# A change to a kernel

A Trainium2 kernel in raw Bass. Each change is traced through the code before it is run; then its result is given, and at the end why.

## The inputs

From the reference program:

~~~python
D_MODEL = 1024
BATCH = 1
SEQ = 256
DEPTH = 1
MLSTM_HEADS = 4
MLSTM_HEAD_DIM = D_MODEL // 8
MLSTM_WIDTH = MLSTM_HEADS * MLSTM_HEAD_DIM
HGRN_HEADS = 4
HGRN_HEAD_DIM = D_MODEL // 8
HGRN_WIDTH = HGRN_HEADS * HGRN_HEAD_DIM
MIX_WIDTH = MLSTM_WIDTH + HGRN_WIDTH
CONV_WIDTH = 4
MLSTM_CHUNK = 64
HGRN_CHUNK = 16
D_FF = ((8 * D_MODEL // 3 + 255) // 256) * 256
FFN_RESIDUAL_WEIGHT = 0.5
EPS = 1e-6
N_MOD = 9
M_NEG = -1e30
PROJ_SPLITS = [MLSTM_WIDTH, MLSTM_WIDTH, MLSTM_WIDTH, MLSTM_WIDTH, 2 * MLSTM_HEADS,
               HGRN_WIDTH, HGRN_WIDTH, HGRN_WIDTH, HGRN_WIDTH]
PROJ_WIDTH = sum(PROJ_SPLITS)
PROJ_IDX = list(np.cumsum(PROJ_SPLITS)[:-1])
CHUNK = 64
Q_BLOCK = 128
FOX_HEADS = 8
FOX_HEAD_DIM = 64
FOX_WIDTH = FOX_HEADS * FOX_HEAD_DIM
RWKV_HEADS = 8
RWKV_HEAD_DIM = 64
RWKV_WIDTH = RWKV_HEADS * RWKV_HEAD_DIM
W_LORA = 64
A_LORA = 64
G_LORA = 128
GN_EPS = 64e-5
PEER_HEADS = 8
PEER_N_KEYS = 128
PEER_N_EXPERTS = PEER_N_KEYS * PEER_N_KEYS
def setup_inputs(seed=0):
    out = dict(first_inputs(seed))
    for name, value in second_inputs(seed + 1).items():
        if name != "x":
            out[name + "_2"] = value
    return out
def setup_inputs(seed=0):
    import zlib
    import numpy as np
    out = dict(_drawn_inputs(seed))
    spreads = {}
    factors = {'ffn1_pre_g': 3.673,
     'ffn1_post_g': 4.79,
     'mix_post_g': 2.893,
     'mlstm_conv_b': 8.0,
     'mlstm_norm_g': 3.788,
     'hgrn_norm_g': 3.726,
     'ffn2_pre_g': 4.123,
     'ffn2_post_g': 5.045,
     'fox_f_bias_2': 35.128,
     'rwkv_w2_2': 8.0,
     'rwkv_k_k_2': 44.794,
     'rwkv_k_a_2': 4.348,
     'rwkv_ln_g_2': 5.377,
     'rwkv_ln_b_2': 45.225,
     'ln1_b_2': 3.945,
     'ln2_b_2': 5.685}
    for name, (base, spread) in spreads.items():
        noise = np.random.default_rng([zlib.crc32(name.encode()), seed]).standard_normal(out[name].shape)
        drawn = base * np.exp(spread * noise) if base else spread * noise
        out[name] = __import__('jax').numpy.asarray(drawn.astype(out[name].dtype))
    for name, factor in factors.items():
        out[name] = (out[name] * factor).astype(out[name].dtype)
    return out
~~~

## The kernel

This version passes the check below. Parts that the changes do not touch are left out, as marked.

~~~python
from contextlib import ExitStack
import concourse.bass as bass
import numpy as np
from concourse import mybir
ALU = mybir.AluOpType
ACT = mybir.ActivationFunctionType
F32 = mybir.dt.float32
F32R = mybir.dt.float32r
FP16 = mybir.dt.float16
U32 = mybir.dt.uint32
AX_X = mybir.AxisListType.X
P = 128
S, D, F = 256, 1024, 2816
TT, KT, FT = S // P, D // P, F // P
# ... lines 15 to 31 left out
SLOTS, CHUNK = 4, 2048
# ... lines 33 to 55 left out
def constants():
# ... lines 57 to 60 left out
    for m in LEVELS:
        half = (t // m) % 2 == 1
# ... lines 63 to 76 left out
def pack(parts):
    at, where = 0, {}
    for name, a in parts.items():
        where[name] = (at, at + a.shape[1])
        at += a.shape[1]
    return np.ascontiguousarray(np.concatenate(list(parts.values()), axis=1)), where
# ... lines 83 to 89 left out
        self.banks, self.done, self.free = banks, done, free
        self.filled, self.emptied = Count(), Count()
# ... lines 92 to 126 left out
def program(nc, dram, out, where):
    ctx = ExitStack()
    with ctx:
        sems = {}
        stream = dram["stream"]
        def sem(name):
            if name not in sems:
                sems[name] = ctx.enter_context(nc.semaphore(name))
            return sems[name]
        def sb(name, shape, dt=F32):
# ... lines 137 to 148 left out
        arena1, arena2, arena3, arena4, arena5 = [arena(f"arena{i}") for i in range(1, 6)]
# ... lines 150 to 161 left out
        def col(name):
            a, b = where["cols"][name]
            return cols[:, a:b]
# ... lines 165 to 167 left out
        A = Banks(banks[:4], sem("act_bank_filled"), sem("act_bank_free"))
# ... lines 169 to 174 left out
        HALF = CHUNK // 2
        def halves(*places):
            return [arena[:, at:at + HALF] for arena, at in places]
# ... lines 178 to 188 left out
        own_at = {"mix": ((arena2, arena2_r, 3072), halves((arena2_r, 5120), (arena5_r, 5632))),
# ... lines 190 to 207 left out
        begun = sem("chunk_begun")
# ... lines 209 to 237 left out
        def top_chunk_act(act, gap=0):
# ... lines 239 to 241 left out
            act.wait_ge(begun, top_chunks.at(g - gap))
            top_chunks.n += 1
            weight_splits["act"].n += 1
            for half, top in enumerate(slot_of("act")):
                nc.scalar.copy(top, ring[:, g % SLOTS, half * HALF:(half + 1) * HALF]).then_inc(sem("weight_top_ready"), 1)
        def rest_chunk_dve(dve, parts=range(2)):
# ... lines 248 to 252 left out
            for i in parts:
                top = slot_of("dve")[i]
                half = slice(i * HALF, (i + 1) * HALF)
# ... lines 256 to 270 left out
        def own_top_act(act, tag):
            whole, _, tops = own_chunk(tag)
            act.wait_ge(sem(f"own_landed_{tag}"), 16)
            for i, top in enumerate(tops):
                nc.scalar.copy(top, whole[:, i * HALF:(i + 1) * HALF]).then_inc(sem(f"own_top_{tag}"), 1)
        def own_rest_pool(pool, tag):
            whole, rest, tops = own_chunk(tag)
            for i, top in enumerate(tops):
                half = slice(i * HALF, (i + 1) * HALF)
# ... lines 280 to 371 left out
        def layer_sum_dve(dve, t, n, first, need):
            at = slice(n * 512, (n + 1) * 512)
# ... lines 374 to 377 left out
            V.emptied.n += 1
# ... lines 379 to 382 left out
        def layer_out_dve(t, shift, tag):
            rstd = inverse_root_dve(t)
            for n in range(2):
                at = slice(n * 512, (n + 1) * 512)
# ... lines 387 to 391 left out
        def residual_halves_dve(dve, t, g, need, tag):
# ... lines 393 to 395 left out
            first = V.emptied.n - 2 * t
            for n in range(2):
                at = slice(n * 512, (n + 1) * 512)
                dve.wait_ge(V.done, first + need[t][n])
                V.emptied.n += 1
# ... lines 401 to 405 left out
        def busy_pe(pe, queue, n):
            c = queue.filled
            pe.wait_ge(queue.free, c.at(c.n + 1))
# ... lines 409 to 419 stand in the diff
                    bank = A.take(pe)
                    for j in range(4):
                        ins = pe.transpose(bank[:, j * P:(j + 1) * P], src[:, t, (k + j) * P:(k + j + 1) * P],
                                           ident)
                    ins.then_inc(A.done, 1)
            if WAITED[tag][2]:
                busy_pe(pe, V, WAITED[tag][2])
# ... lines 427 to 433 left out
        def turn_split_dve(dve, first_bank, parts=range(2 * TT)):
            for i in parts:
# ... lines 436 to 441 left out
        def moving_pe(pe, queue, k_tiles=KT, src=None):
            src = yT if src is None else src
            two = [queue.take(pe), queue.take(pe)]
            for c in range(0, k_tiles, 4):
                w = next_chunk(pe)[:, :].rearrange("p (k n) -> p k n", k=4)
                for t in range(TT):
                    for k in range(4):
                        ins = pe.matmul(two[t][:, :], src[:, c + k, t * P:(t + 1) * P], w[:, k, :],
                                        start=(c + k == 0), stop=(c + k == k_tiles - 1))
                        if t == 0 and k == 0:
                            ins.then_inc(begun, 1)
                    if c + k == k_tiles - 1:
                        ins.then_inc(queue.done, 1)
        def staying_pe(pe, queue, src=None):
# ... lines 456 to 458 left out
            for j in range(2):
                for k in range(KT):
                    ins = pe.matmul(bank[:, j * S:(j + 1) * S], w[:, k, j * P:(j + 1) * P], src[:, k, :],
                                    start=(k == 0), stop=(k == KT - 1))
                    if j == 0 and k == 0:
                        ins.then_inc(begun, 1)
            ins.then_inc(queue.done, 1)
        def moving_split_pe(pe, queue):
            two = [queue.take(pe), queue.take(pe)]
            for c in range(0, KT, 4):
                w = next_split_chunk(pe, 4)
                for t in range(TT):
                    for k in range(4):
                        first, last = three_passes(pe, two[t][:, :], (y_top[:, t, c + k, :], y_rest[:, t, c + k, :]), w[k],
                                                   c + k == 0, c + k == KT - 1)
                        if t == 0 and k == 0:
                            first.then_inc(begun, 1)
                    if c + k == KT - 1:
                        last.then_inc(queue.done, 1)
        def staying_split_pe(pe, queue):
            bank = queue.take(pe)
            w = next_split_chunk(pe, KT)
            for j in range(2):
                for k in range(KT):
# ... lines 483 to 485 left out
                    if j == 0 and k == 0:
                        first.then_inc(begun, 1)
            last.then_inc(queue.done, 1)
        def own_split_pe(pe, queue, tag):
# ... lines 490 to 496 left out
            for j in range(2):
                for k in range(KT):
                    if j == 0 and k == KT // 2:
                        pe.wait_ge(A.free, turned)
                    at = slice(j * P, (j + 1) * P)
# ... lines 502 to 505 left out
        def output_pe(pe, stage, tag):
# ... lines 507 to 516 left out
            for c in (0, 4):
                w = next_split_chunk(pe, 4)
                for t in range(TT):
                    pe.wait_ge(A.free, turned_at[tag] + 4 + 2 * t + c // 4 + 1)
                    first, last = part(w, 0, t, c)
                    if t == 0:
                        first.then_inc(begun, 1)
# ... lines 524 to 526 left out
            for t in range(TT):
                for c in (0, 4):
                    first, last = part(w[c // 4], 1, t, c)
                    if t == c // 4:
                        first.then_inc(begun, 1)
                    if c:
                        last.then_inc(V.done, 1)
        V_seen, V_end, chunk_at = {}, {}, {"ffn1": 2 * 4}
        silu_c = tiny[:, 0:KT * 32].rearrange("p (k n) -> p k n", k=KT)
# ... lines 536 to 547 stand in the diff
                pe.matmul(bank[0:32, :], ones_32, arena1[:, tile * 512:(tile + 1) * 512], start=True, stop=False)
            w = next_chunk(pe)[:, :].rearrange("p (k n) -> p k n", k=4)
            for k in range(4):
                ins = pe.matmul(bank[32 * k:32 * k + 32, :], silu_c[:, 4 * c + k, :], w[:, k, :],
                                start=(c == 0 and k > 0), stop=(c == 1))
                if k == 0:
                    ins.then_inc(begun, 1)
# ... lines 555 to 564 left out
        def ada_groups_pe(pe, tile, halves=(0, 1)):
            if 0 in halves:
                ada_groups_pe.bank = A.take(pe)
            bank = ada_groups_pe.bank
            for c in halves:
                w = next_chunk(pe)[:, :].rearrange("p (k n) -> p k n", k=4)
                for k in range(4):
                    ins = pe.matmul(bank[32 * k:32 * k + 32, :], silu_c[:, 4 * c + k, :], w[:, k, :],
                                    start=(c == 0), stop=(c == 1 and k > 0))
                    if k == 0:
                        ins.then_inc(begun, 1)
            if 1 not in halves:
                return
            pe.matmul(bank[0:32, :], ones_32, arena1[:, tile * 512:(tile + 1) * 512], start=False, stop=True
                      ).then_inc(A.done, 1)
        def ada_sum_pe(pe, tile, but=0):
            A.evacuated_but(pe, but)
            bank = A.take(pe)
            pe.matmul(bank[:, :], cst("ones"), partial(tile), start=True, stop=True).then_inc(A.done, 1)
        def ada_groups_act(act, tile):
            bank = A.get(act)
            nc.scalar.copy(partial(tile), bank[:, :]).then_inc(A.free, 1)
        def ada_sum_act(act, tile):
            bank = A.get(act)
            nc.scalar.activation(arena1[:, tile * 512:(tile + 1) * 512], bank[:, :], ACT.Copy, scale=1.0 / 32
                                 ).then_inc(A.free, 1)
# ... lines 591 to 621 left out
        def ada_act(act):
            act.wait_ge(sem("cols_in"), 16)
            nc.scalar.activation(col("c"), col("c"), ACT.Silu).then_inc(sem("silu_c"), 1)
# ... lines 625 to 639 left out
        def ada_dve(dve):
            v(nc.vector.memset(tiny[:, :], 1.0))
            dve.wait_ge(sem("silu_c"), 1)
# ... lines 643 to 646 left out
            for n, tile in enumerate(FIRST_ROWS[:2]):
                at = slice(n * 512, (n + 1) * 512)
                await_mark(dve, f"row{tile}")
# ... lines 650 to 653 left out
            for n in range(2):
                bank = V.get(dve)
                at = slice(n * 512, (n + 1) * 512)
# ... lines 657 to 677 left out
        def ada_behind_sums_pe(pe, where):
            for tile in BEHIND[where]:
                ada_sum_pe(pe, tile, but=1)
        def late_groups_act(act, where):
            A.through(act)
            ada_groups_act(act, BEHIND[where][1])
        def ada_behind_sums_act(act, where):
            for tile in BEHIND[where]:
                ada_sum_act(act, tile)
            mark(f"rows_behind_{where}", A.free, 4 + A.emptied.n)
        def ada_rest_dve(dve):
            await_mark(dve, "hosted_rows")
# ... lines 690 to 694 left out
        def late_gate_dve(dve, g, weight, gain, where):
            await_mark(dve, f"rows_behind_{where}")
            dve.wait_ge(sem("late_gains_in"), 16)
            v(nc.vector.scalar_tensor_tensor(mod[:, g, :], mod[:, g, :], weight, gains[:, gain, :], ALU.mult, ALU.mult))
# ... lines 699 to 705 stand in the diff
            if i not in ROW_BEHIND:
                return
            h = ROW_BEHIND.index(i)
            tile, c = HOSTED[h // 2], h % 2
            if h == 0:
                dve.wait_ge(sem("ada_b_in1"), 16)
            dve.wait_ge(row_landed[h % 2], 32 * (h // 2 + 1))
            for k in range(4):
                dve.wait_ge(sem("row_step"), 4 * h + k)
# ... lines 715 to 722 stand in the diff
            bank = A.get(act)
            nc.scalar.copy(row(tile), bank[:, :]).then_inc(A.free, 1)
        def top_of_tile_act(act, i):
            top_chunks.n = split_at[i]
            top_chunk_act(act, 1 if i == 1 else 0)
        def rest_of_tile_dve(dve, i):
            rest_chunks.n = split_at[i]
            rest_chunk_dve(dve)
        def first_tile_pe(pe, queue):
# ... lines 732 to 735 left out
            for half in range(2):
                if half == 0:
# ... lines 738 to 742 left out
                for j in range(2):
                    at = slice(j * P, (j + 1) * P)
                    for k in range(half * 4, half * 4 + 4):
                        first, last = three_passes(pe, bank[:, j * S:(j + 1) * S].rearrange("p (t s) -> p t s", t=TT),
                                                   (tops[half][:, k % 4, at], rest[:, k, at]),
                                                   (y_top[:, :, k, :], y_rest[:, :, k, :]), j == k == 0, j == 1 and k == KT - 1)
                        if j == k == 0:
                            first.then_inc(begun, 1)
            last.then_inc(queue.done, 1)
        def ffn_pe(pe, tag):
# ... lines 753 to 755 left out
            else:
                split_stage_behind_own("pe", "ffn")
                turn_pe(pe, yb, tag)
                ada_groups_pe(pe, BEHIND["mix"][1])
# ... lines 760 to 763 left out
            if tag == "ffn1":
                assert chunks.n == split_at[0]
# ... lines 766 to 789 left out
            for g in range(FT // 2 - 2):
                w = next_split_chunk(pe, 2)
                for t in range(TT):
# ... lines 793 to 795 left out
                    if t == 0:
                        first.then_inc(begun, 1)
# ... lines 798 to 800 left out
            for t in range(TT):
                for i in range(2):
                    first = down_part(last_two[i], FT // 2 - 2 + i, t)
                    if t == i:
                        first.then_inc(begun, 1)
# ... lines 806 to 820 left out
        def ffn_act(act, tag):
            if tag == "ffn2":
                turn_split_act(act, (1,))
                late_groups_act(act, "mix")
# ... lines 825 to 835 left out
            if tag == "ffn1":
                for i in range(FT):
                    gate(i, i)
                    if i in SUM_BEHIND:
                        row_sum_act(act, SUM_BEHIND[i])
                    if i == 3:
                        act.dma_start(arena2[:, D:2 * D], dram["gains"][D:2 * D].partition_broadcast(P)).then_inc(sem("gains_in"), 16)
                    if i == 7:
                        act.dma_start(arena2[:, 2 * D:3 * D], dram["gains"][2 * D:3 * D].partition_broadcast(P)
                                      ).then_inc(sem("gains_in"), 16)
                for i in range(FT + 1, FT + FT // 2 - 1):
# ... lines 847 to 854 stand in the diff
                bank_root_act(act, V_end[tag], 0, BY_TOKEN)
                norm_root_act(act, 0, sem("sum_mix"), 1)
                bank_root_act(act, V_end[tag], 1, BY_TOKEN)
                act.dma_start(norms, dram["norms"].partition_broadcast(P)).then_inc(sem("norms_in"), 16)
# ... lines 859 to 864 stand in the diff
                ada_behind_sums_act(act, "mix")
                for _ in range(FT // 2 - 2):
                    top_chunk_act(act)
                top_chunk_act(act, 2)
                own_top_act(act, "mix2")
# ... lines 870 to 872 left out
                tops_behind_own_act("mix2", "mix2")
        mix2_rows = 2 * ADA + FT + FT // 2 + 6 + 10 + 4 + FT + FT // 2
        gates = Count()
        def ffn_dve(dve, tag, sc, sh, g):
            if tag == "ffn2":
                rests_behind_own_dve("ffn", tag)
                turn_split_dve(dve, turned_at[tag], (1, 2, 3))
            def hidden_tile(i, j):
                if tag == "ffn1":
                    rest_of_tile_dve(dve, i + 1)
                    if i < FT - 1:
# ... lines 884 to 889 left out
                nc.vector.tensor_tensor(hT[:, i, :], sgate[:, (V.emptied.n - 1) % 4, :], bank[:, S:2 * S], ALU.mult
# ... lines 891 to 893 left out
                if tag == "ffn1" and i == FT - 1:
                    row_part_dve(dve, i)
            if tag == "ffn1":
                for i in range(FT):
                    hidden_tile(i, i)
            else:
                loop(dve, FT, 4, hidden_tile,
                     [(V.emptied, 4), (gates, 4), (rest_chunks, 4), (weight_splits["dve"], 4), (v_steps, 4)])
            for i in range(1, FT // 2):
                if tag == "ffn1":
                    rest_of_tile_dve(dve, FT + i)
                    row_part_dve(dve, FT + i - 1)
# ... lines 906 to 923 left out
        def mark(name, semaphore, value):
            marks[name] = (semaphore, value)
        def await_mark(dve, name):
            dve.wait_ge(*marks[name])
# ... lines 928 to 948 left out
        square_junk = arena2[:, 2072:4120].rearrange("p (i s) -> p i s", i=16)
# ... lines 950 to 959 left out
        def narrow_sum_dve(dst, bank, bias):
            parts = bank[:, 0:32].rearrange("p (t x g) -> p t x g", t=TT, x=2)
            v(nc.vector.tensor_tensor(dst, parts[:, :, 0, :], bias.unsqueeze(1).broadcast_to([P, TT, 8]), ALU.add))
            nc.vector.tensor_tensor(dst, parts[:, :, 1, :], dst, ALU.add).then_inc(V.free, 1)
        def narrow_pe(pe, n):
            bank = V.take(pe)
            for t in range(TT):
                both = bank[:, 2 * t * n:2 * (t + 1) * n].rearrange("p (x n) -> p x n", x=2)
                for k in range(KT):
                    at = slice(k * n, (k + 1) * n)
# ... lines 970 to 988 left out
                ins.then_inc(V.done, 1)
        def mix_pe(pe):
            ada_groups_pe(pe, BEHIND["ffn1"][0])
            split_stage_behind_own("pe", "mix")
            turn_pe(pe, yb, "mix")
            ada_groups_pe(pe, BEHIND["ffn1"][1])
            chunk_at["mix"] = chunks.n
            own_split_pe(pe, A, "mix")
            ada_behind_sums_pe(pe, "ffn1")
            pe.wait_ge(sem("masks_in"), 16)
            pe.wait_ge(sem("narrow_mix"), 1)
            narrow_pe(pe, 8)
# ... lines 1001 to 1015 left out
            def values_piece(i):
# ... lines 1017 to 1020 left out
                for k in range(KT):
# ... lines 1022 to 1025 left out
                    if (i, k) in ((0, 0), (3, 4)):
                        first.then_inc(begun, 1)
                last.then_inc(V.done, 1)
            def decays(i):
                h, t = divmod(i, TT)
                at = slice(h * P, (h + 1) * P)
# ... lines 1032 to 1096 left out
                ins.then_inc(V.done, 1)
            for i in range(HEADS * TT):
                if i < HEADS * TT - 1:
                    decays(i + 1)
# ... lines 1101 to 1110 stand in the diff
            turn_pe(pe, yb, "mixed")
            output_pe(pe, "w_out", "mixed")
            V_end["mix"] = V.filled.n
            ada_groups_pe(pe, BEHIND["mix"][0])
        def mix_act(act):
            turn_split_act(act, (1,))
            top_chunk_act(act)
            late_groups_act(act, "ffn1")
            act.wait_ge(sem("conv_pad"), 1)
            for c in range(4):
                bank = A.get(act)
                nc.scalar.copy(conv_in[:, 2 * c:2 * c + 2, PAD:], bank[:, :].rearrange("p (j s) -> p j s", j=2)
                               ).then_inc(A.free, 1)
                mark(f"conv_in{c}", A.free, 4 + A.emptied.n)
                top_chunk_act(act)
# ... lines 1126 to 1139 left out
            mark("forget", A.free, 4 + A.emptied.n)
# ... lines 1141 to 1148 left out
            def conv_silu(h):
                act.wait_ge(sem("conv_done"), 5 + h)
                for c in (h, HEADS + h):
                    ins = nc.scalar.activation(qk_ch[:, c, :], qk_ch[:, c, :], ACT.Silu, bias=col("conv_b")[:, c:c + 1])
# ... lines 1153 to 1163 left out
            mark("mix_gates", A.free, 4 + A.emptied.n)
# ... lines 1165 to 1182 left out
            def decay_exp(i):
# ... lines 1184 to 1187 left out
                mark(f"decay{i}", A.free, 4 + A.emptied.n)
# ... lines 1189 to 1196 left out
            for i in range(last + 1):
# ... lines 1198 to 1215 left out
                    head_roots(8, last - 1).then_inc(sem("h_roots"), 1)
                if i == last - 2:
                    act.wait_ge(sem("gains_mixed"), 2)
# ... lines 1219 to 1229 stand in the diff
            head_roots(8 + last, 1).then_inc(sem("h_root"), 1)
            act.wait_ge(V.free, 4 + quad_at[last])
            act.dma_start(arena2[:, 3 * D:6 * D], dram["gains"][3 * D:6 * D].partition_broadcast(P)
# ... lines 1233 to 1236 left out
            act.wait_ge(begun, chunk_at["w_out"] + 2)
            own_top_act(act, "ffn2")
            bank_root_act(act, V_end["mix"], 0, BY_HALF)
            norm_root_act(act, 0, sem("sum_ffn2"), 1)
            bank_root_act(act, V_end["mix"], 1, BY_HALF)
            ada_groups_act(act, 16)
            turn_split_act(act, (0,))
            norm_root_act(act, 1, sem("sum_ffn2"), 2)
            tops_behind_own_act("ffn", "ffn2")
        def mix_pool(pool):
            pool.wait_ge(sem("masks_in"), 16)
            pool.wait_ge(begun, chunk_at["mix"] + 2)
            nc.gpsimd.tensor_copy(decay_r, cst("decay")).then_inc(sem("decay_rounded"), 1)
            pool.wait_ge(sem("norms_in"), 16)
            await_mark(pool, "mix_gates")
# ... lines 1252 to 1268 left out
        def mix_dve(dve):
            vec = nc.vector
            turn_split_dve(dve, turned_at["mix"], (1, 2, 3))
# ... lines 1272 to 1286 left out
            for c in range(8):
                if c % 2 == 0:
                    await_mark(dve, f"conv_in{c // 2}")
# ... lines 1290 to 1307 left out
            await_mark(dve, "forget")
# ... lines 1309 to 1363 left out
            def decay(i):
                h, t = divmod(i, TT)
                await_mark(dve, f"decay{i}")
# ... lines 1367 to 1384 left out
            def take_out(i):
                h, t = divmod(i, TT)
                at = slice(W1 + h * P, W1 + (h + 1) * P)
# ... lines 1388 to 1419 left out
                    take_out(i - 1)
            take_out(last)
            turn_split_dve(dve, turned_at["mixed"])
# ... lines 1423 to 1429 stand in the diff
            normed_dve(0, SH3, "ffn2")
            residual_dve(dve, 1, G2, BY_HALF, "ffn2")
            ahead_dve(dve, 1, SC3, "ffn2")
            turn_split_dve(dve, turned_at["ffn2"], (0,))
            normed_dve(1, SH3, "ffn2")
        U = lambda arena, i, n=1: arena[:, i * D:(i + n) * D]
        C4 = lambda x: x.rearrange("p (q s) -> p q s", q=PAIRS)
        gates2 = U(arena1, 0, 4).rearrange("p (t w) -> p t w", t=TT)
        fqk = U(arena1, 4, 2).rearrange("p (c s) -> p c s", s=S)
        fv = U(arena1, 6).rearrange("p (t w) -> p t w", t=TT)
        yf, yr = C4(U(arena1, 7)), C4(U(arena1, 8))
        fdm = arena2[:, 0:FOX_H * 384].rearrange("p (h s) -> p h s", h=FOX_H)
        past_masks = const[:, where["const"]["decay"][0]:where["const"]["keep"][1]]
        fsT = past_masks[:, 0:4 * 384].rearrange("p (b s) -> p b s", b=4)
        raw = arena3[:, 0:14 * (S + 1)].rearrange("p (c s) -> p c s", c=14)
        shifted = arena4[:, 0:14 * S].rearrange("p (c s) -> p c s", s=S)
        r_c, k_c, v_c = shifted[:, 0:4], shifted[:, 4:8], shifted[:, 8:12]
        wa, gl = shifted[:, 12], shifted[:, 13]
        lora = U(arena4, 4)
        lw, cs, cb, kk, ai, bonus, g_c = [C4(U(arena5, i)) for i in range(7)]
        kap, bet, kh, rh = lw, cb, kk, r_c
        ec, tmp = C4(U(arena3, 0)), C4(U(arena3, 1))
# ... lines 1452 to 1460 left out
        LC, BD = [m4(arena2, 0, P), m4(arena1, 4096, P)], [m4(arena2, 512, P), m4(arena1, 4608, P)]
        v_bd, u_bd, GT = [[blocks4(arena2, at), blocks4(arena1, at + 4096)] for at in (1024, 1536, 2048)]
        Qp, u_st = [[m4(arena2, at, DH), m4(arena1, at + 4096, DH)] for at in (2560, 2816)]
        v_st, bet_st, kh_st = [[m4(arena2, at, DH), m4(arena3, at + 1024, DH)] for at in (3072, 3328, 3584)]
        bet_bd, X, w_st = blocks4(arena2, 3840), m4(arena2, 4352, P), m4(arena2, 4864, DH)
        lower = m4(arena2, 5120, DH)
        inverse = [m4(arena2, 5376, DH), m4(arena2, 5632, DH)]
        powers = [m4(arena3, 4864, P), m4(arena4, 1024, P)]
        state = [arena3[:, 2304 + 256 * i:2560 + 256 * i].rearrange("p (q n) -> p q n", q=PAIRS) for i in range(2)]
        PAR = [slice(0, DH), slice(DH, P)]
# ... lines 1471 to 1530 left out
        def half(x, i):
# ... lines 1532 to 1557 left out
        def group_centre_dve(dve, g):
            vec, x = nc.vector, of_group(yr, g)
            await_mark(dve, f"y_chunks{g}")
# ... lines 1561 to 1836 left out
        def recurrence_dve(dve, fox_part):
            for g in range(ROUNDS):
# ... lines 1839 to 1848 left out
                await_mark(dve, f"written{g}")
# ... lines 1850 to 1859 left out
                await_mark(dve, f"erased{g}")
# ... lines 1861 to 1870 left out
                await_mark(dve, f"solve{g}")
# ... lines 1872 to 1876 left out
        def mix2_pe(pe):
# ... lines 1878 to 1925 left out
            def fox_part(i):
# ... lines 1927 to 1932 left out
                for k in range(4):
                    ins = pe.matmul(bank[:, :], yf[:, k, t * P:(t + 1) * P], fox_chunk[n][:, k, :], start=(k == 0), stop=(k == 3))
                    if t == k == 0:
                        ins.then_inc(begun, 1)
# ... lines 1937 to 1940 left out
            def merge_part(n, t):
                bank = V.take(pe)
                for k in range(4):
                    ins = pe.matmul(bank[:, :], yr[:, k, t * P:(t + 1) * P], chunk_two[n][:, k, :], start=(k == 0), stop=(k == 3))
                    if k == 0 and t == n:
                        ins.then_inc(begun, 1)
# ... lines 1947 to 1958 left out
        def mix2_act(act):
# ... lines 1960 to 1962 left out
            for c in range(11):
# ... lines 1964 to 1968 left out
                else:
                    nc.scalar.copy(half(fqk, c - 7), two(bank)).then_inc(A.free, 1)
# ... lines 1971 to 1988 left out
                if c == 5:
                    for i in range(2):
                        bank = A.get(act)
                        nc.scalar.copy(half(g_c, i), two(bank)).then_inc(A.free, 1)
                if c == 7:
                    for i in range(2):
                        bank = A.get(act)
                        nc.scalar.activation(half(tmp, i), two(bank), ACT.Sqrt).then_inc(A.free, 1)
# ... lines 1997 to 2025 left out
            for n in range(2):
                for t in range(TT):
                    at = gates2[:, t, n * D:(n + 1) * D]
                    act.wait_ge(A.free, 4 + A.emptied.n)
# ... lines 2030 to 2039 left out
            act.dma_start(arena2[:, 0:2 * D], dram["lns"][0:2 * D].partition_broadcast(P)).then_inc(sem("lns_in"), 16)
# ... lines 2041 to 2044 left out
        def mix2_dve(dve):
# ... lines 2046 to 2050 left out
            def shift_dve(c):
                at = (2 * c - 2) % 14
                await_mark(dve, f"raw{c}")
# ... lines 2054 to 2108 left out
            await_mark(dve, "decay_and_a")
# ... lines 2110 to 2119 left out
            await_mark(dve, "norms")
# ... lines 2121 to 2151 left out
            for i in range(2):
                bank = V.get(dve)
                vec.tensor_tensor(half(bonus, i), half(v_c, i), two(bank), ALU.mult).then_inc(V.free, 1)
# ... lines 2155 to 2265 left out
        def peer_pe(pe):
# ... lines 2267 to 2275 left out
            for t in range(TT):
                for h0 in range(0, NH2, 4):
# ... lines 2278 to 2280 left out
                    for h in range(h0, h0 + 4):
                        ins = pe.matmul(bank[:, (h - h0) * P:(h - h0 + 1) * P], qT[:, h, t * P:(t + 1) * P], keys[:, h, :],
                                        start=True, stop=True)
                        if t == h == 0:
                            ins.then_inc(begun, 1)
# ... lines 2286 to 2371 left out
            for t in range(TT):
                tokens = slice(t * P, (t + 1) * P)
                for g in (NKEY - 2, NKEY - 1):
# ... lines 2375 to 2378 left out
                    for n in range(2):
                        outs = slice(n * 512, (n + 1) * 512)
# ... lines 2381 to 2388 left out
        def peer_act(act):
# ... lines 2390 to 2397 left out
            def top_expert():
# ... lines 2399 to 2402 left out
                full = 16 * (n // E_SLOTS + 1)
                act.wait_ge(expert_landed[n % E_SLOTS], full if tops.term is None else tops.term * (16 // E_SLOTS) + full)
                if n >= 3:
# ... lines 2406 to 2412 stand in the diff
                for h0 in range(0, NH2, 4):
                    bank = A.get(act)
                    nc.scalar.copy(scores[:, t, h0:h0 + 4, :], bank[:, :].rearrange("p (h k) -> p h k", h=4)
                                   ).then_inc(A.free, 1)
                mark(f"scores{t}", A.free, 4 + A.emptied.n)
# ... lines 2418 to 2443 left out
            for what, tile, group in merged_items():
# ... lines 2445 to 2451 left out
                if what == "P":
                    for t in range(TT):
                        bank = A.get(act)
                        at = slice(t * P, (t + 1) * P)
# ... lines 2456 to 2469 left out
        def pick_dve(dve, t):
            vec = nc.vector
            await_mark(dve, f"scores{t}")
# ... lines 2473 to 2475 left out
            halves = top_s.rearrange("p (h c) k -> p h c k", c=2)
            v(vec.tensor_copy(top_f.rearrange("p h c k -> p (h c) k"), top_i))
            await_mark(dve, "scores1")
# ... lines 2479 to 2497 left out
        def peer_dve(dve):
# ... lines 2499 to 2515 left out
            await_mark(dve, "picks_turned")
# ... lines 2517 to 2615 left out
        ada_at = list(range(4 * ADA_FIRST // 2)) + [4 * ADA_FIRST // 2 + 2 * i + 1 for i in range(2 * ADA - 2 * ADA_FIRST)]
        ffn1_at = [2 * ADA_FIRST + 2 * i for i in range(2 * ADA - 2 * ADA_FIRST)]
        ffn1_at += range(2 * ADA + len(ffn1_at), 2 * ADA + FT + FT // 2)
        rest_at = 2 * ADA + FT + FT // 2
        tile_at = lambda tiles: [ada_at[2 * i + c] for i in tiles for c in range(2)]
        source = tile_at(FIRST_ROWS)
        for i in range(FT + FT // 2):
            source.append(ffn1_at[i])
# ... lines 2624 to 2636 stand in the diff
        def _(sp):
            sp.dma_start(cols[:, :], dram["cols"]).then_inc(sem("cols_in"), 16)
            for g in range(SLOTS):
                sp.dma_start(ring[:, g, :], stream[source[g]]).then_inc(landed[g], 16)
                if g == 1:
                    sp.dma_start(const[:, 0:2 * P], dram["const"][:, 0:2 * P]).then_inc(sem("const_in"), 16)
            for g in range(SLOTS, len(source)):
                if g == 29:
                    sp.dma_start(const[:, 2 * P:], dram["const"][:, 2 * P:]).then_inc(sem("masks_in"), 16)
                sp.wait_ge(begun, g - 2)
                sp.dma_start(ring[:, g % SLOTS, :], stream[source[g]]).then_inc(landed[g % SLOTS], 16)
                if g in row_behind:
                    h = row_behind.index(g)
                    if h >= 2:
# ... lines 2651 to 2656 stand in the diff
                        sp.wait_ge(sem("row_step"), 8 * len(HOSTED))
                    sp.dma_start(own_chunk(tag)[0], stream[own_rows[tag]]).then_inc(sem(f"own_landed_{tag}"), 16)
            sp.wait_ge(begun, len(source) - 3)
            sp.dma_start(numbers, dram["numbers"].partition_broadcast(P)).then_inc(sem("numbers_in"), 16)
            for g in range(E_SLOTS):
                sp.wait_ge(begun, len(source) - 2 + g // 2)
                sp.dma_start(expert_w[:, g, :], dram["experts"][g]).then_inc(expert_landed[g], 16)
            with sp.Fori(0, 2 * NKEY // E_SLOTS - 1) as i:
                for j in range(E_SLOTS):
                    sp.wait_ge(expert_begun, i * E_SLOTS + j + 2)
                    sp.dma_start(expert_w[:, j, :], dram["experts"][(i + 1) * E_SLOTS + j]).then_inc(expert_landed[j], 16)
            sp.dma_start(yT_flat[:, :], dram["lns"][2 * D:4 * D].partition_broadcast(P)).then_inc(sem("last_norm_in"), 16)
            for i in range(2 * TT):
                t, at = i // 2, slice(i % 2 * 512, (i % 2 + 1) * 512)
                sp.wait_ge(sem("y_result"), i + 1)
                sp.dma_start(out.rearrange("b (t p) d -> p (b t) d", p=P)[:, t, at], xh[:, t, at]).then_inc(sem("out_written"), 16)
            sp.wait_ge(sem("out_written"), 16 * 2 * TT)
        @block.tensor
        def _(pe):
# ... lines 2676 to 2678 left out
            ffn_pe(pe, "ffn2")
# ... lines 2680 to 2682 left out
        def _(act):
            act.dma_start(xh[:, :, :], dram["x"].rearrange("b (t p) d -> p (b t) d", p=P)).then_inc(sem("x_in"), 16)
            act.dma_start(arena2[:, 0:D], dram["gains"][0:D].partition_broadcast(P)).then_inc(sem("first_gain_in"), 16)
# ... lines 2686 to 2689 left out
            ffn_act(act, "ffn2")
            mix2_act(act)
            peer_act(act)
        @block.gpsimd
        def _(pool):
            for i, part in enumerate((slice(0, 512 * ADA_FIRST), slice(512 * ADA_FIRST, N_MOD * D))):
# ... lines 2696 to 2701 stand in the diff
                own_rest_pool(pool, tag)
            peer_pool(pool)
        @block.vector
        def _(dve):
# ... lines 2706 to 2712 left out
            ffn_dve(dve, "ffn2", SC3, SH3, G3)
            mix2_dve(dve)
            peer_dve(dve)
def layout(inputs):
# ... lines 2717 to 2723 left out
    ffn = [np.concatenate([gate_up(x[n + "_w_gate"][0], x[n + "_w_up"][0]), down(x[n + "_w_down"][0])])
           for n in ("ffn1", "ffn2")]
    keys = np.ascontiguousarray(x["peer_sub_keys_2"][0].transpose(3, 0, 1, 2)).reshape(1, P, CHUNK)
# ... lines 2727 to 2729 left out
    stream = np.concatenate([
        ada[:8], mixed.reshape(-1, P, CHUNK), ffn[0][turns:],
# ... lines 2732 to 2745 left out
    mats, where = {"stream": stream, "const": const, "cols": cols, "lora": np.ascontiguousarray(lora)}, {}
# ... lines 2747 to 2756 left out
def kernel(**inputs):
# ... lines 2758 to 2761 left out
    arrays, where = layout(inputs)
    dram = {k: nc.dram_tensor(f"in_{k}", a.shape, _mybir.dt.from_np(a.dtype), kind="ExternalInput").ap()
# ... lines 2764 to 2768 left out
~~~

## The check

Each version is built for the chip and then run in the instruction-level simulator with its race detector on. The run must end, and the outputs must be finite and agree with the reference within bounds. A version can fail by a data race, a semaphore race, a deadlock, NaN or inf, wrong values, a read of memory that it has not written, or a refusal by the build. The simulator fills memory that was never written with NaN and refuses most reads of bytes that still belong to an earlier tile.

## Change 1, to the kernel above

~~~diff
--- before.py
+++ after.py
@@ -409,11 +409,13 @@
             for _ in range(n):
                 pe.matmul(queue.banks[c.n % 4][:, 0:P], ident, ident, start=True, stop=True)
         IN_HALVES = ("mix", "ffn2", "mix2", "peer")
-        WAITED = {"mix": (0, 16, 0), "ffn2": (0, 14, 0), "mix2": (0, 6, 5), "merged": (0, 0, 3), "peer": (0, 13, 4),
+        WAITED = {"mix": (0, 12, 0), "ffn2": (0, 14, 0), "mix2": (0, 6, 5), "merged": (0, 0, 3), "peer": (0, 13, 4),
                   "mixed": (0, 0, 0)}
         def turn_pe(pe, src, tag, ready=None):
             turned_at[tag] = A.filled.n
             for t in range(TT):
+                if tag == "mix" and t == 1:
+                    row_sum_pe(pe, POOLED[-1])
                 busy_pe(pe, A, WAITED[tag][t])
                 for k in range(0, KT, 4):
                     pe.wait_ge(sem(ready or f"y_{tag}"), 2 * t + k // 4 + 1 if tag in IN_HALVES else t + 1)
@@ -536,12 +538,12 @@
         ADA, ADA_FIRST = N_MOD * D // 512, 4
         FIRST_ROWS = [2, 3, 0, 1]
         HOSTED = [4, 5, 6, 7, 8, 9]
-        LOOPED = {0: 12, 2: 13, 4: 14, 5: 15}
+        POOLED = [12, 13, 14, 15]
         BEHIND = {"ffn1": (10, 11), "mix": (16, 17)}
         def partial(tile):
             if tile < ADA_FIRST:
                 return arena3[:, tile * 512:(tile + 1) * 512]
-            where, at = {10: (arena3, 2048), 12: (arena2, 0), 14: (arena2, 1024), 16: (arena2, 0)}[tile - tile % 2]
+            where, at = {10: (arena3, 2048), 16: (arena2, 0)}[tile - tile % 2]
             return where[:, at + tile % 2 * 512:at + tile % 2 * 512 + 512]
         def first_rows_pe(pe, bank, tile, c):
             if c == 0:
@@ -699,7 +701,7 @@
         row = lambda tile: arena1[:, tile * 512:(tile + 1) * 512]
         ROW_BEHIND = [2 * h + 1 for h in range(2 * len(HOSTED))]
         split_at = [2 * ADA_FIRST + i for i in range(FT + FT // 2)]
-        SUM_BEHIND = {6: 4, 10: 5, 14: 6, 18: 7, FT - 1: 8, FT + 4: 9}
+        SUM_BEHIND = {6: 4, 10: 5, 13: 12, 14: 6, 18: 7, 20: 13, FT - 1: 8, FT + 4: 9, FT + 7: 14}
         row_places = [halves((arena2, 3072), (arena2, 4096)), halves((arena2, 5120), (arena5, 5632))]
         row_landed = [sem(f"row_landed{j}") for j in range(2)]
         def row_part_dve(dve, i):
@@ -715,8 +717,28 @@
                 w = row_places[h % 2][k // 2][:, k % 2 * 512:(k % 2 + 1) * 512]
                 nc.vector.scalar_tensor_tensor(row(tile), w, col("c")[:, 4 * c + k:4 * c + k + 1], row(tile),
                                                ALU.mult, ALU.add).then_inc(sem("row_step"), 1)
+        POOL_BEHIND = [6, 10, 14, 18, 22, 25, 27, 29]
+        pool_places = [halves((arena4, 1024), (arena2, 0)), halves((arena1, 0), (arena1, HALF))]
+        pool_landed = [sem(f"pool_row_landed{j}") for j in range(2)]
+        def row_part_pool(pool, h):
+            tile, c = POOLED[h // 2], h % 2
+            if h == 0:
+                pool.wait_ge(sem("silu_c"), 1)
+                pool.wait_ge(sem("ada_b_in1"), 16)
+            pool.wait_ge(pool_landed[h % 2], 32 * (h // 2 + 1))
+            parts = [pool_places[h % 2][k // 2][:, k % 2 * 512:(k % 2 + 1) * 512] for k in range(4)]
+            for k, w in enumerate(parts):
+                nc.gpsimd.tensor_scalar(w, w, col("c")[:, 4 * c + k:4 * c + k + 1], 1.0, ALU.mult, ALU.mult
+                                        ).then_inc(sem("pool_row_scaled"), 1)
+            for k, w in enumerate(parts):
+                pool.wait_ge(sem("pool_row_scaled"), 4 * h + k + 1)
+                pool.wait_ge(sem("pool_row_step"), 4 * h + k)
+                nc.gpsimd.tensor_tensor(row(tile), row(tile), w, ALU.add).then_inc(sem("pool_row_step"), 1)
         def row_sum_pe(pe, tile):
-            pe.wait_ge(sem("row_step"), 8 * (HOSTED.index(tile) + 1))
+            if tile in POOLED:
+                pe.wait_ge(sem("pool_row_step"), 8 * (POOLED.index(tile) + 1))
+            else:
+                pe.wait_ge(sem("row_step"), 8 * (HOSTED.index(tile) + 1))
             bank = A.take(pe)
             pe.matmul(bank[:, :], cst("ones"), row(tile), start=True, stop=True).then_inc(A.done, 1)
         def row_sum_act(act, tile):
@@ -847,8 +869,10 @@
                     top_of_tile_act(act, i)
                     if i - 2 >= FT and i - 2 in SUM_BEHIND:
                         row_sum_act(act, SUM_BEHIND[i - 2])
-                        mark("hosted_rows", A.free, 4 + A.emptied.n)
+                        if SUM_BEHIND[i - 2] == HOSTED[-1]:
+                            mark("hosted_rows", A.free, 4 + A.emptied.n)
                 act.wait_ge(sem("rows_scaled"), 1)
+                act.wait_ge(sem("pool_row_step"), 4 * 7)
                 top_chunk_act(act, 2)
                 own_top_act(act, "mix")
                 root_table_act()
@@ -859,6 +883,8 @@
                 ada_groups_act(act, 10)
                 turn_split_act(act, (0,))
                 norm_root_act(act, 1, sem("sum_mix"), 2)
+                row_sum_act(act, POOLED[-1])
+                mark("pooled_rows", A.free, 4 + A.emptied.n)
                 tops_behind_own_act("mix", "mix")
             else:
                 loop(act, FT, 4, gate, [(filled, 4), (top_chunks, 4), (weight_splits["act"], 4)])
@@ -1101,10 +1127,6 @@
                 attend(i)
                 if i:
                     read_out(i - 1)
-                if i in LOOPED:
-                    ada_groups_pe(pe, LOOPED[i])
-                if i - 1 in LOOPED:
-                    ada_sum_pe(pe, LOOPED[i - 1], but=3)
             read_out(HEADS * TT - 1)
             pe.wait_ge(sem("m_normed"), 1)
             pe.wait_ge(sem("h_scaled"), TT)
@@ -1219,11 +1241,6 @@
                     split_stage("act", "w_out")
                     top_chunks.n = chunk_at["w_out"]
                     top_chunk_act(act, 8)
-                if i in LOOPED:
-                    ada_groups_act(act, LOOPED[i])
-                if i - 1 in LOOPED:
-                    ada_sum_act(act, LOOPED[i - 1])
-                    mark("looped_rows", A.free, 4 + A.emptied.n)
             a(head_square(last - 1))
             head_roots(8 + last - 1, 1).then_inc(sem("h_root"), 1)
             a(head_square(last))
@@ -1423,7 +1440,7 @@
             for _ in range(3):
                 rest_chunk_dve(dve)
             late_gate_dve(dve, G2, 1.0, 3, "ffn1")
-            await_mark(dve, "looped_rows")
+            await_mark(dve, "pooled_rows")
             v(nc.vector.scalar_tensor_tensor(mod[:, SC3, :], mod[:, SC3, :], 1.0, gains[:, 4, :], ALU.add, ALU.mult))
             residual_dve(dve, 0, G2, BY_HALF, "ffn2")
             ahead_dve(dve, 0, SC3, "ffn2")
@@ -2406,7 +2423,7 @@
                     act.wait_ge(expert_begun, tops.at(n - 2))
                 tops.n += 1
                 nc.scalar.copy(expert_top[:, n % E_SLOTS, :], expert_w[:, n % E_SLOTS, :]).then_inc(expert_top_ready, 1)
-            act.wait_ge(begun, stream.shape[0] - len(own_at) - 2 * len(HOSTED))
+            act.wait_ge(begun, stream.shape[0] - len(own_at) - 2 * len(HOSTED + POOLED))
             for _ in range(2):
                 top_expert()
             for t in range(TT):
@@ -2624,13 +2641,14 @@
         source += tile_at(BEHIND["ffn1"])
         own_rows = {"mix": rest_at, "ffn2": rest_at + 20, "mix2": mix2_rows + 10, "peer": mix2_rows + 29}
         source += [rest_at + i for i in (*range(1, 12), 14, 15, 12, 13)]
-        source += tile_at(LOOPED.values()) + list(range(rest_at + 16, rest_at + 20)) + tile_at(BEHIND["mix"])
+        source += list(range(rest_at + 16, rest_at + 20)) + tile_at(BEHIND["mix"])
         source += range(rest_at + 21, mix2_rows)
         source += [mix2_rows + i for i in (4, 5, 6, 7, 8, 9, 0, 1, 2, 3)]
         source += [*range(mix2_rows + 11, mix2_rows + 29), *range(mix2_rows + 30, stream.shape[0])]
-        assert sorted(source + list(own_rows.values()) + tile_at(HOSTED)) == list(range(stream.shape[0]))
+        assert sorted(source + list(own_rows.values()) + tile_at(HOSTED) + tile_at(POOLED)) == list(range(stream.shape[0]))
         assert len(source) % SLOTS == 0
         row_behind = [split_at[0] + i + 1 for i in ROW_BEHIND]
+        pool_behind = [split_at[0] + i + 1 for i in POOL_BEHIND]
         own_behind = {split_at[FT + 4]: "mix", source.index(rest_at + 16) + 3: "ffn2", source.index(rest_at + 21) + 16: "mix2",
                       source.index(mix2_rows + 25) + 3: "peer"}
         @block.sync
@@ -2651,6 +2669,12 @@
                         sp.wait_ge(sem("row_step"), 4 * (h - 1))
                     for place, half in zip(row_places[h % 2], (slice(0, HALF), slice(HALF, CHUNK))):
                         sp.dma_start(place, stream[tile_at(HOSTED)[h]][:, half]).then_inc(row_landed[h % 2], 16)
+                if g in pool_behind:
+                    h = pool_behind.index(g)
+                    if h >= 2:
+                        sp.wait_ge(sem("pool_row_step"), 4 * (h - 1))
+                    for place, half in zip(pool_places[h % 2], (slice(0, HALF), slice(HALF, CHUNK))):
+                        sp.dma_start(place, stream[tile_at(POOLED)[h]][:, half]).then_inc(pool_landed[h % 2], 16)
                 if g in own_behind:
                     tag = own_behind[g]
                     if tag == "mix":
@@ -2696,6 +2720,8 @@
                 nc.gpsimd.memset(arena1[:, part], 0.0).then_inc(sem("rows_zero"), 1)
                 pool.wait_ge(sem("rows_zero"), i + 1)
                 pool.dma_start(arena1[0:1, part], dram["ada_b"][part].partition_broadcast(1)).then_inc(sem(f"ada_b_in{i}"), 16)
+            for h in range(2 * len(POOLED)):
+                row_part_pool(pool, h)
             own_rest_pool(pool, "mix")
             mix_pool(pool)
             for tag in ("ffn2", "mix2", "peer"):
~~~

### Trace

**Step 1. The hunks.**
- `WAITED["mix"]` goes from 16 to 12 filler matmuls. `turn_pe` for "mix" at t == 1 now calls `row_sum_pe(pe, POOLED[-1])`, one extra take of queue A.
- `LOOPED` becomes `POOLED = [12, 13, 14, 15]`, and `partial` loses 12 and 14.
- `SUM_BEHIND` gains 13: 12, 20: 13 and FT + 7: 14.
- New: `POOL_BEHIND`, `pool_places` (arena4 1024:2048, arena2 0:1024, arena1 0:2048), `pool_landed`, and `row_part_pool` with semaphores `pool_row_scaled` and `pool_row_step`. `row_sum_pe` picks its semaphore by tile.
- `ffn_act`: conditional mark, a wait on `pool_row_step` 28, then `row_sum_act(act, 15)` and mark "pooled_rows" after `norm_root_act(act, 1, ...)`.
- `mix_pe` and `mix_act` lose the looped groups and sums. `mix_dve` awaits "pooled_rows".
- `peer_act`'s count, `source` and its assertion change. SP gains the pool loads, and the Pool block gains eight `row_part_pool` calls.

**Step 2. SP loads against Pool.** `split_at[0]` = 8, so `pool_behind` = 15, 19, 23, 27, 31, 34, 36, 38. At g = 15, h = 0 nothing extra is waited. At g = 23, h = 2 the wait is `pool_row_step` >= 4, which h = 0's four adds meet, so its buffers are read out. At g = 38, h = 7 the wait is 24, meaning h = 5 is done. Each visit adds two DMAs of 16, and Pool waits `32 * (h // 2 + 1)` on its slot's own semaphore. The next visit to a slot is issued only after the earlier one was consumed, so a partial count cannot stand in.

**Step 3. Can PE stall on tiles 12 to 14?** Tile 12 needs 16 steps, from h = 0 and 1, loaded at g = 15 and 19. The latter waits `begun` >= 17, which is tile 8, while the sum stands at tile 13. Tile 13 needs g = 27, so `begun` 25 (tile 16), against 20. Tile 14 needs g = 34, so `begun` 32 (index 23), against 29. No cycle appears. The ACT loop runs i = 23 to 31, so i - 2 reaches 29 on its last trip and takes tile 14. PE's matching lines 766 to 800 are partly left out.

**Step 4. Pool arithmetic.** `tensor_scalar` and `tensor_tensor` use SBUF only, as the Trainium skill's GPSIMD page requires. Scaled part k is waited at 4h + k + 1, and the row's previous add at 4h + k. `silu_c` and `ada_b_in1` are waited at h = 0. Each add sees completed inputs.

**Step 5. Are the borrowed bytes free?** arena1 0:2048 holds the rows of tiles 0 to 3, and arena2 0:1024 the first gain. Both serve the first norm. The first reuse follows `begun` >= 13 and 17, after tile matmuls that need the normalised input. arena4 1024:2048 is governed by left-out lines; the printed wait on 28 precedes the next stage's tops. No printed line contradicts it.

**Step 6. Bank numbers in the mix turn.** `turned_at[tag] = A.filled.n`; call it T. Before the change the takes were T, T+1 for t = 0 and T+2, T+3 for t = 1. Now they are T, T+1, then T+2 for the row sum, then T+3, T+4. Group 11 follows at T+5.

ACT's order is group 10, `turn_split_act(act, (0,))`, row sum, `turn_split_act(act, (1,))`, group 11. That agrees with PE.

DVE gets only `turned_at["mix"]` and part numbers: (1, 2, 3) in `mix_dve`, and the printed ffn2 pattern takes part 0 earlier. Does anything shift parts 2 and 3 by one? The body of `turn_split_dve` is left out, but the diff does not alter it or its calls. The printed `output_pe` wait, `turned_at[tag] + 4 + 2 * t + c // 4 + 1`, shows the convention of four consecutive banks. On that convention part 2 would subtract from the row-sum bank T+2 and part 3 from T+3. That would be a finite wrong value in `y_rest`, visible at the final comparison.

**Step 7. Who frees A's banks in that turn?** The row sum's release is ACT's: `nc.scalar.copy(row(tile), bank[:, :]).then_inc(A.free, 1)`. The turn's banks are split by ACT and then DVE, and the `A.free` count per part in `output_pe` places a part's release after its split, which DVE finishes. Two engines therefore increment `A.free`.

The older code guards the handover: `late_groups_act` calls `A.through(act)` before ACT releases group 11. Does `row_sum_act` have such a guard? Its body is only `A.get(act)` and the copy. Preceding it is `norm_root_act(act, 1, sem("sum_mix"), 2)`, which waits for a DVE sum taken before `normed_dve(1)`. DVE's part 1 stands in `mix_dve`, after all of `ffn_dve`. Nothing orders ACT's row-sum increment after the release of T+1.

**Step 8. The PE waits.** A take of bank n waits `A.free` >= n + 1 by the form `queue.free, c.at(c.n + 1)` in `busy_pe`, with the four initially free banks counted. Group 11 takes n = T+5 and needs T+6, meaning T and T+1 are free. The count T+5 comes with part 0. The next can be DVE's part 1 or ACT's row-sum copy of T+2. With ACT's, PE may write bank (T+5) % 4, the same as T+1, while DVE still has to read it.

So one wait can be met by different unordered increments, and an overwrite of T+1 is its possible consequence.

**Step 9. Remaining places.** Removed groups and their sums go together on PE and ACT, and the "looped_rows" wait is replaced. `source` drops eight entries, so its length stays a multiple of four. `peer_act`'s count subtracts 2 * 10, matching `tile_at(HOSTED)` plus `tile_at(POOLED)`.

**Step 10. Weighing.** The loads and Pool arithmetic close. The extra bank inside the turn breaks at least two things. The release on `A.free` is unordered between ACT and DVE on every schedule, and is met during the mix turn. The shifted bank numbers give wrong values. An overwrite of T+1 depends on timing. The forecast is a semaphore race first, with wrong values as the runner-up.

Verdict before the run: it fails with a semaphore race (chance of passing: 7 in 100).

### Result

The version failed with a semaphore race.

~~~text
SemaphoreRace: PE (I-2051) waits for semaphore $101 act_bank_free >= 22, which can be met by Activation (I-11096) (incremented it to 22) and also by DVE (I-13688) (incremented it to 23): on hardware the wait may pass after either.
~~~

## Trying a fix

Step 8 found this fault: PE's `act_bank_free` >= 22 is likely group 11's take, where Activation's row-sum release can give 22 and DVE's part 1 gives 23. `row_sum_pe` inside `turn_pe` also shifts the banks of step 6. Tile 15's sum has to precede the turn on both PE and Activation.

~~~diff
--- before.py
+++ after.py
@@ -415,6 +415,4 @@
             turned_at[tag] = A.filled.n
             for t in range(TT):
-                if tag == "mix" and t == 1:
-                    row_sum_pe(pe, POOLED[-1])
                 busy_pe(pe, A, WAITED[tag][t])
                 for k in range(0, KT, 4):
@@ -882,8 +880,8 @@
                 act.dma_start(norms, dram["norms"].partition_broadcast(P)).then_inc(sem("norms_in"), 16)
                 ada_groups_act(act, 10)
+                row_sum_act(act, POOLED[-1])
+                mark("pooled_rows", A.free, 4 + A.emptied.n)
                 turn_split_act(act, (0,))
                 norm_root_act(act, 1, sem("sum_mix"), 2)
-                row_sum_act(act, POOLED[-1])
-                mark("pooled_rows", A.free, 4 + A.emptied.n)
                 tops_behind_own_act("mix", "mix")
             else:
@@ -1016,4 +1014,5 @@
         def mix_pe(pe):
             ada_groups_pe(pe, BEHIND["ffn1"][0])
+            row_sum_pe(pe, POOLED[-1])
             split_stage_behind_own("pe", "mix")
             turn_pe(pe, yb, "mix")
~~~

Group 10 and the row sum are now released in turn by Activation before it splits the first turned bank, so DVE's releases follow both. The turn has four consecutive banks again. PE waits for 32 Pool steps earlier, but the last load needs only `begun` >= 36, which ffn1's chunks supply, so no cycle appears. The remaining risk is a hidden fault in the borrowed arenas or in left-out users of the counts. Chance of passing: 77 in 100.

The patched version passed the check.

The pass confirms that moving tile 15's sum out of the turn cures the race; the version was not run on a chip. It does not show which take raised it, nor the bank shift, which is a guess at left-out lines. "Tile 15's sum has to precede the turn" is too strong: after group 11, behind `A.through(act)`, would likely do. PE now waits for Pool's 32 adds before the turn, so that overlap is given up.

## Why change 1 failed

A wait must not be meetable by either of two unordered increments of different engines, since the count does not say which bank is free. The rule is in the message. Before the change no row sum's ACT release stood inside this turn, and `A.through(act)` preceded group 11's. A chip can be harmed, depending on timing: PE may write a bank that DVE has still to read, and the values are lost. Where the two accesses overlap on one quadrant of the bank, the Trainium skill's PSUM page says that `PSUM_COLLISION` is raised and that the reader mostly gets wrong data.

The trace in hindsight. Steps 7 and 8 decided it. One count is false: step 3 says tile 12 needs 16 steps, but `row_sum_pe` waits for `8 * (POOLED.index(tile) + 1)`, which is 8, the four adds of h = 0 and the four of h = 1. The step's conclusion does not depend on it. Recounted and right: g = 15 to 38, waits 4 and 24, `begun` 17, 25 and 32, ACT's last trip 31, eight `source` entries, 2 * 10.

The bank shift of step 6 rests on the left-out body of `turn_split_dve` and was not tested alone; the patched version keeps the turn's four takes consecutive, so it lacks that. The order of part 0 against `sum_mix` 2, and the buffers of step 5, also rest on left-out lines; the patched version's pass supports step 5 in the simulator only.

To carry over. When a use of a bank queue is moved into a stretch whose banks another engine releases, list every increment of the shared free semaphore between takes. For each wait, check that every release it does not count is ordered after the wait, or after the releases that the wait counts. `A.through(act)`, whose body is left out, appears to give the second kind of order before group 11 here.
